# A change to a kernel

A Trainium2 kernel in raw Bass. Each change is traced through the code before it is run; then its result is given, and at the end why.

## The inputs

From the reference program:

~~~python
D_MODEL = 1024
BATCH = 1
SEQ = 2048
DEPTH = 1
CHUNK = 64
POOL_WIDTH = D_MODEL // 2
N_POOL_GROUPS = 4
POOL_GROUP = POOL_WIDTH // N_POOL_GROUPS
POOL_WINDOWS = (2, 4, 8, 16)
CONV_WIDTH = D_MODEL // 2
CONV_K = 3
N_BRANCHES = 2
N_EXPERTS = 64
TOP_K = 8
EXPERT_HIDDEN = 256
SHARED_HIDDEN = 256
ROUTED_SCALE = 2.5
ROW_BLOCK = 128
EPS = 1e-6
IN_COLS = POOL_WIDTH + 3 * CONV_WIDTH + N_BRANCHES * D_MODEL
kernel_name = "hybrid_pool_shortconv_moe_block"
_drawn_inputs = setup_inputs
def setup_inputs(seed: int = 0) -> dict:
    key = jax.random.key(seed)
    ks = jax.random.split(key, 24)
    f32 = jnp.float32
    nrm = lambda k, shape, fan_in: jax.random.normal(k, shape, f32) * (fan_in ** -0.5)
    d = D_MODEL
    return {
        "x": jax.random.normal(ks[0], (BATCH, SEQ, d), f32),
        "g_mix": 1.0 + 0.05 * jax.random.normal(ks[1], (d,), f32),
        "w_in": nrm(ks[2], (d, IN_COLS), d),
        "b_gate": 0.05 * jax.random.normal(ks[3], (N_BRANCHES * d,), f32),
        "w_pool_group": nrm(ks[4], (N_POOL_GROUPS, POOL_GROUP, POOL_GROUP), POOL_GROUP),
        "pool_scale": 1.0 + 0.1 * jax.random.normal(ks[5], (POOL_WIDTH,), f32),
        "w_pool_out": nrm(ks[6], (POOL_WIDTH, d), POOL_WIDTH),
        "conv_w": nrm(ks[7], (CONV_K, CONV_WIDTH), CONV_K),
        "w_conv_out": nrm(ks[8], (CONV_WIDTH, d), CONV_WIDTH),
        "w_o": nrm(ks[9], (d, d), d),
        "g_ffn": 1.0 + 0.05 * jax.random.normal(ks[10], (d,), f32),
        "w_router": nrm(ks[11], (d, N_EXPERTS), d),
        "router_bias": 0.01 * jax.random.normal(ks[12], (N_EXPERTS,), f32),
        "e_gate": nrm(ks[13], (N_EXPERTS, d, EXPERT_HIDDEN), d),
        "e_up": nrm(ks[14], (N_EXPERTS, d, EXPERT_HIDDEN), d),
        "e_down": nrm(ks[15], (N_EXPERTS, EXPERT_HIDDEN, d), EXPERT_HIDDEN),
        "s_gate": nrm(ks[16], (d, SHARED_HIDDEN), d),
        "s_up": nrm(ks[17], (d, SHARED_HIDDEN), d),
        "s_down": nrm(ks[18], (SHARED_HIDDEN, d), SHARED_HIDDEN),
        "g_final": 1.0 + 0.05 * jax.random.normal(ks[19], (d,), f32),
    }
def setup_inputs(seed=0):
    import zlib
    import numpy as np
    out = dict(_drawn_inputs(seed))
    spreads = {}
    factors = {}
    for name, (base, spread) in spreads.items():
        noise = np.random.default_rng([zlib.crc32(name.encode()), seed]).standard_normal(out[name].shape)
        drawn = base * np.exp(spread * noise) if base else spread * noise
        out[name] = __import__('jax').numpy.asarray(drawn.astype(out[name].dtype))
    for name, factor in factors.items():
        out[name] = (out[name] * factor).astype(out[name].dtype)
    return out
~~~

## The kernel

This version passes the check below. Parts that the changes do not touch are left out, as marked.

~~~python
# ... lines 1 to 4 stand in the diff
F32 = mybir.dt.float32
F32R = mybir.dt.float32r
BF16 = mybir.dt.bfloat16
I32 = mybir.dt.int32
U32 = mybir.dt.uint32
ALU = mybir.AluOpType
ACT = mybir.ActivationFunctionType
AX = mybir.AxisListType
P = 128
D = 1024
S = 2048
KD = D // P
T = 512
NCH = S // T
TT = T // P
NT = S // P
G = 4
# ... lines 22 to 24 left out
UNITS = 48
MERGE0, BACK0 = 4 * G, 4 * G + 3 * MT
NE = 64
TOPK = 8
H = 256
# ... lines 30 to 41 stand in the diff
    eng.wait_ge(sem, value)
def carry(eng, marks):
    eng.sem_inc(marks[eng.engine.name], 1)
def ds1(i):
    return bass.ds(i, 1)
# ... lines 47 to 50 left out
def build(nc, x, units, wgroup, pool_scale, conv_w, b_gate, g_mix, g_ffn, g_final, w_router,
# ... lines 52 to 75 stand in the diff
        ident = sb("eye", [P, P])
        tri = sb("triangle", [P, P])
        ones = sb("ones", [P, P])
# ... lines 79 to 88 left out
        wg = sb("wg", [P, G, P])
        wgh = sb("wgh", [P, G, P], F32R)
        wgl = sb("wgl", [P, G, P], F32R)
        raw = sb("raw", [P, 2, D])
# ... lines 93 to 106 left out
        h2 = sb("h2", [P, D])
        h2t = sb("h2t", [P, KD, P])
# ... lines 109 to 118 left out
        cv = sb("cv", [P, 2 + T])
# ... lines 120 to 125 left out
        biased = sb("biased", [P, NE])
        top = sb("top", [P, TOPK])
        idx = sb("idx", [P, TOPK], U32)
        idxf = sb("idxf", [P, TOPK])
        hot = sb("hot", [P, TOPK, NE])
        hotx = win[1][:, 0:TOPK * NE].rearrange("p (k e) -> p k e", k=TOPK)
# ... lines 132 to 158 stand in the diff
        ps_t8 = ps_t[:, :, :].rearrange("p b (k t) -> p (b k) t", t=P)
        ps_a = ctx.enter_context(nc.psum_tensor("ps_a", [P, 512], F32))
# ... lines 161 to 164 left out
        dram_set = sem("dram_set")
# ... lines 166 to 210 left out
        tab_a = sem("tab_a")
# ... lines 212 to 219 stand in the diff
            return bank.rearrange("p (k t) -> p k t", t=P)
# ... lines 221 to 228 left out
        def _(sp):
# ... lines 230 to 237 left out
            for i in range(2):
                sp.dma_start(x2[:, i:i + 1, :], x_chunks[0][:, i:i + 1, :]).then_inc(first_in[i], 16)
                if i == 0:
                    sp.dma_start(gmix[:, :], g_mix).then_inc(gmix_in, 16)
# ... lines 242 to 277 left out
        def _(pool):
# ... lines 279 to 306 left out
            nc.gpsimd.iota(blank[:, :, 0], pattern=[[1, P]], base=S, channel_multiplier=0)
            nc.gpsimd.memset(blank[:, :, 1], 0)
# ... lines 309 to 314 stand in the diff
            carry(pool, marks)
            pool.dma_start(acc[S:S + P, :], h2[:, :]).then_inc(dram_set, 16)
            pool.dma_start(lists[SHARED_LIST * ROWS:, :].rearrange("(p r) two -> p r two", p=P),
                           shared_list[:, :, :]).then_inc(dram_set, 16)
            at = 0
            while at < SHARED_LIST * ROWS:
                parts = min(P, (SHARED_LIST * ROWS - at) // P)
                rows = lists[at:at + parts * P, :].rearrange("(p r) two -> p r two", p=parts)
                last = at + parts * P == SHARED_LIST * ROWS
                pool.dma_start(rows, blank[0:parts, :, :]).then_inc(list_out if last else dram_set, 16)
# ... lines 325 to 330 stand in the diff
                    x_load(c * TT + (TT + 2 + i), i % 2)
            prep(0)
            pool.wait_ge(dram_set, SETS)
# ... lines 334 to 356 left out
            pool.wait_ge(list_out, 16 * TOPK * NT + 16)
# ... lines 358 to 363 stand in the diff
                nc.tensor.matmul(out_, sl, vh, start=first, stop=False)
                nc.tensor.matmul(out_, sh, vl, start=False, stop=False)
                return nc.tensor.matmul(out_, sh, vh, start=False, stop=last)
            def unit(u, k, out_):
                pe.wait_ge(unit_ready, u + 1)
                s = k % 2
                for kd in range(KD):
                    last = three(out_, uh[s][:, kd, :], ul[s][:, kd, :], hh[:, kd, :], hl[:, kd, :],
                                 kd == 0, kd == KD - 1)
                last.then_inc(unit_done, 1)
            def group(c, g):
                pe.wait_ge(pooled_split, c * G + g + 1)
                wait(pe, a_split, c * G + g)
# ... lines 377 to 380 left out
            def turn_x(n, s):
                pe.wait_ge(x_normed, n + 1)
                wait(pe, x_split, n)
# ... lines 384 to 523 left out
            pe.sem_inc(logits_done, 1)
            pe.sem_inc(ranked, 1)
            pe.wait_ge(ident_in_sb, 16)
            for i in range(TT):
                pe.wait_ge(x_normed, i + 1)
                wait(pe, x_split, i - 1)
# ... lines 530 to 532 left out
                last.then_inc(x_turned, 1)
# ... lines 534 to 542 left out
            pe.wait_ge(tab_a, 1)
            nc.tensor.matmul(banks[0][0:NE, 0:1], over[:, 0:NE], nblk[:, :], start=True, stop=True).then_inc(tab_b, 1)
            pe.wait_ge(tab_c, 1)
# ... lines 546 to 551 stand in the diff
                return nc.scalar.activation(dst, src, ACT.Copy, **kw)
            def split_hi(u, k):
# ... lines 554 to 556 left out
                wait(act, unit_done, u - 1)
                copy(uh[s][:, :, :].rearrange("p k n -> p (k n)"), raw[:, s, :]).then_inc(unit_hi, 1)
            def split_next(base, k):
                u = base + k + 2
                if not isinstance(u, int):
                    act.wait_ge(raw_in[k % 2], 8 * base + 16 * (k // 2 + 2))
# ... lines 563 to 567 left out
            def x_high(n, tok):
                act.wait_ge(x_turned, n + 1)
                copy(hh[:, :, tok], ps_t8[:, :, :]).then_inc(x_hi, 1)
            def y_square(i, added, col=YCOL):
                act.wait_ge(x2_added, added)
# ... lines 573 to 698 left out
        def _(dve):
# ... lines 700 to 964 left out
            V.tensor_copy(nblk_i[:, :], total[:, :])
            dve.drain()
# ... lines 967 to 973 stand in the diff
# ... lines 974 to 982 left out
            V.tensor_scalar(over[:, :], iota_j[:, :], bend[:, 0:1], None, ALU.is_ge).then_inc(tab_c, 1)
            dve.wait_ge(tab_d, 1)
            eid_ps, first_ps = banks[1][0:1, 0:NB], banks[2][0:1, 0:NB]
            V.tensor_copy(table[:, 0:NB], eid_ps)
            V.tensor_copy(eid_f[:, :], eid_ps)
# ... lines 988 to 1023 stand in the diff
        hid = sb("hid", [P, H])
# ... lines 1025 to 1045 stand in the diff
        xs_split = sem("xs_split")
# ... lines 1047 to 1053 left out
        y_ready = sem("y_ready")
        y_out = [sem(f"y_out{s}") for s in range(2)]
        acc_in = [sem(f"acc_in{s}") for s in range(2)]
        z_added = sem("z_added")
        z_mean = sem("z_mean")
        z_rstd = sem("z_rstd")
        z_normed = sem("z_normed")
# ... lines 1061 to 1084 stand in the diff
                    src = experts[e] if isinstance(e, int) else experts[ds1(e % (NE + 1))].rearrange(
# ... lines 1086 to 1156 stand in the diff
            n = pairs(pool)
# ... lines 1158 to 1170 stand in the diff
                pool.wait_ge(z_mean, t + 1)
                carry(pool, marks)
# ... lines 1173 to 1176 left out
                at = out_tiles[t] if isinstance(t, int) else out_tiles[ds1(t)].rearrange(
                    "a p d -> p (a d)")
                pool.dma_start(at, y[s][:, :]).then_inc(y_out[s], 16)
            with pool.Fori(0, SHARED_PAIRS) as m:
# ... lines 1181 to 1188 stand in the diff
            for t in (NT - 2, NT - 1):
                finish(t, t % 2)
            last = n + SHARED_PAIRS
# ... lines 1192 to 1198 stand in the diff
            def three(out_, sh, sl, vh, vl, first, last):
# ... lines 1200 to 1226 stand in the diff
                        last = three(ps_gu[s][:, :], xh[s][:, kd, :], xl[s][:, kd, :],
                                     ph_[:, b * 512:(b + 1) * 512], pl_[:, b * 512:(b + 1) * 512],
                                     kd == 0, kd == KD - 1)
# ... lines 1230 to 1245 stand in the diff
            def turn_hidden(j):
                pe.wait_ge(hid_ready, j + 1)
                wait(pe, hid_split, j)
                for kk in range(2):
                    last = nc.tensor.transpose(ps_h[:, kk, :], hid[:, kk * P:(kk + 1) * P], ident[:, :])
                last.then_inc(hid_turned, 1)
# ... lines 1252 to 1281 stand in the diff
            i = n + SHARED_PAIRS
            down(i * 2, 0, NE, NT - 2)
# ... lines 1284 to 1286 left out
        def _(act):
            def copy(dst, src, **kw):
                return nc.scalar.activation(dst, src, ACT.Copy, **kw)
            def pieces_hi(e, lo, hi, j):
                if lo < KP:
                    wait(act, gu_done, j)
                if hi > KP:
                    act.wait_ge(down_done, j + 1)
                for p in range(lo, hi):
                    act.wait_ge(piece_in[p], (e + 1) * 16)
                    at = (e % 2) * PIECES + p
                    dst = wh[:, at, :] if isinstance(at, int) else wh[:, ds1(at), :].rearrange(
                        "q a f -> q (a f)")
                    copy(dst, raw[:, p, :]).then_inc(piece_hi, 1)
# ... lines 1301 to 1307 stand in the diff
                nc.scalar.activation(sg[:, :], ps_gu[s][:, 0:H], ACT.Sigmoid).then_inc(gate_sig, 1)
            def hidden_high(j, s):
# ... lines 1310 to 1329 stand in the diff
                    j = i * 2 + d
# ... lines 1331 to 1345 stand in the diff
                                     accum_out=mean[:, s:s + 1]).then_inc(z_mean, 1)
            with act.Fori(0, SHARED_PAIRS) as m:
# ... lines 1348 to 1360 left out
        def _(dve):
            V = nc.vector
            def pieces_lo(e, lo, hi):
                for p in range(lo, hi):
                    dve.wait_ge(piece_hi, e * PIECES + (p + 1))
                    at = (e % 2) * PIECES + p
# ... lines 1367 to 1375 stand in the diff
                wait(dve, hid_turned, j)
                V.tensor_tensor(hid[:, :], ps_gu[s][:, 0:H], sg[:, :], ALU.mult)
# ... lines 1378 to 1380 left out
            def hidden_low(j, s):
# ... lines 1382 to 1395 stand in the diff
                for d in (1, 2):
                    j = i * 2 + d
# ... lines 1398 to 1413 stand in the diff
                                       in1=gfin[:, :], op0=ALU.mult, op1=ALU.mult
                                       ).then_inc(z_normed, 1)
            with dve.Fori(0, SHARED_PAIRS) as m:
                i = m + n
                for d in (1, 2):
                    s = d % 2
# ... lines 1420 to 1434 stand in the diff
    a = {k: np.asarray(v) for k, v in locals().items()}
    rows = lambda v: np.ascontiguousarray(np.broadcast_to(v.reshape(1, -1), (P, v.size)))
    slices = lambda w: w.reshape(-1, P, w.shape[1]).transpose(1, 0, 2)
# ... lines 1438 to 1441 left out
    units = []
# ... lines 1443 to 1447 left out
    wo = slices(a["w_o"])
    for h in range(2):
# ... lines 1450 to 1457 stand in the diff
    for e in range(NE):
        experts[e] = expert(a["e_gate"][e], a["e_up"][e], a["e_down"][e])
    t = np.arange(HALO)
    inv = np.stack([1.0 / np.minimum(t + 1, w) for w in WINDOWS]).astype(np.float32)
    iotas = np.zeros((3, P, NB), np.float32)
    iotas[0] = 1.0
# ... lines 1464 to 1493 left out
~~~

## The check

Each version is built for the chip and then run in the instruction-level simulator with its race detector on. The run must end, and the outputs must be finite and agree with the reference within bounds. A version can fail by a data race, a semaphore race, a deadlock, NaN or inf, wrong values, a read of memory that it has not written, or a refusal by the build. The simulator fills memory that was never written with NaN and refuses most reads of bytes that still belong to an earlier tile.

## Change 1, to the kernel above

~~~diff
--- before.py
+++ after.py
@@ -1,4 +1,5 @@
 from contextlib import ExitStack
+from typing import NamedTuple
 import numpy as np
 import concourse.bass as bass
 from concourse import mybir
@@ -30,12 +31,19 @@
 SCALE = 2.5
 EPS = 1e-6
 SHARED_BLOCKS = S // P
-NBMAX = S * TOPK // P + NE
-NB = NBMAX + SHARED_BLOCKS + 4
+NBMAX = S * TOPK // P + 2 * NE - 8
+NB = NBMAX + SHARED_BLOCKS + 8
+NBT = (NB + P - 1) // P
+Q = 4
+DQ = D // Q
 ROWS = S
 LISTS = NE + 2
 SHARED_LIST = NE + 1
 PIECES = 6
+class Slots(NamedTuple):
+    quarters: object
+    token: object
+    weight: object
 def wait(eng, sem, value):
     if isinstance(value, int) and value <= 0:
         return
@@ -52,24 +60,29 @@
           router_bias, experts, inv_count, ident, tri, iotas, out):
     acc = nc.dram_tensor("acc", [S + P, D], F32, kind="Internal").ap()
     h2_dram = nc.dram_tensor("h2_dram", [S + P, D], F32, kind="Internal").ap()
+    acc_odd = nc.dram_tensor("acc_odd", [S + P, D], F32, kind="Internal").ap()
     lists = nc.dram_tensor("lists", [LISTS * ROWS, 2], I32, kind="Internal").ap()
     with ExitStack() as ctx:
         def sem(name):
             return ctx.enter_context(nc.semaphore(name))
         marks = {n: sem(f"mark_{n}") for n in ("Pool", "PE", "DVE", "SP", "Activation")}
-        table = ctx.enter_context(nc.sbuf_tensor("table", [1, 3 * NB + 2], I32))
+        table = ctx.enter_context(nc.sbuf_tensor("table", [1, 2 * NB + 2], I32))
+        slots = Slots(ctx.enter_context(nc.sbuf_tensor("slot_quarters", [P, NB, Q], I32)),
+                      ctx.enter_context(nc.sbuf_tensor("slot_token", [P, NB], F32)),
+                      ctx.enter_context(nc.sbuf_tensor("slot_weight", [P, NB], F32)))
         expert_raw = ctx.enter_context(nc.sbuf_tensor("expert_raw", [P, PIECES, D], F32))
         piece_in = [sem(f"piece_in{p}") for p in range(PIECES)]
-        route(nc, sem, marks, table, expert_raw, piece_in, experts, acc, h2_dram, lists, x, units, wgroup, pool_scale, conv_w, b_gate,
-              g_mix, g_ffn, w_router, router_bias, inv_count, ident, tri, iotas)
-        mixture(nc, sem, marks, table, expert_raw, piece_in, acc, h2_dram, lists, experts, ident,
+        route(nc, sem, marks, table, slots, expert_raw, piece_in, experts, acc, acc_odd, h2_dram, lists, x, units,
+              wgroup, pool_scale, conv_w, b_gate, g_mix, g_ffn, w_router, router_bias, inv_count, ident, tri, iotas)
+        mixture(nc, sem, marks, table, slots, expert_raw, piece_in, (acc, acc_odd), h2_dram, experts, ident,
                 g_final, out)
-def route(nc, sem, marks, table, expert_raw, piece_in, experts, acc, h2_dram, lists, x, units, wgroup, pool_scale, conv_w, b_gate,
-          g_mix, g_ffn, w_router, router_bias, inv_count, ident_in, tri_in, iotas):
+def route(nc, sem, marks, table, slots, expert_raw, piece_in, experts, acc, acc_odd, h2_dram, lists, x, units,
+          wgroup, pool_scale, conv_w, b_gate, g_mix, g_ffn, w_router, router_bias, inv_count, ident_in, tri_in, iotas):
     x_tiles = x.rearrange("(n p) d -> n p d", p=P)
     acc_chunks = acc[0:S, :].rearrange("(c i p) d -> c p i d", p=P, i=TT)
     x_chunks = x.rearrange("(c i p) d -> c p i d", p=P, i=TT)
     h2_tiles = h2_dram.rearrange("(n p) d -> n p d", p=P)
+    list_blocks = lists.rearrange("(b p) two -> b (p two)", p=P)
     with ExitStack() as ctx:
         def sb(name, shape, dt=F32):
             return ctx.enter_context(nc.sbuf_tensor(name, shape, dt))
@@ -132,27 +145,32 @@
         mask = sb("mask", [P, NE])
         w8 = sb("w8", [P, TOPK])
         den = sb("den", [P, 1])
-        rank = sb("rank", [P, NE])
+        rank = biased[:, :]
         r8 = sb("r8", [P, TOPK])
         taken = sb("taken", [P, NE])
         total = sb("total", [NE, 1])
         tokid = sb("tokid", [P, NT], I32)
         pay = sb("pay", [P, TOPK, 2], I32)
         dest = sb("dest", [P, TOPK], I32)
-        tail_pay = sb("tail_pay", [P, TT, TOPK, 2], I32)
-        tail_dest = sb("tail_dest", [P, TT, TOPK], I32)
-        blank = sb("blank", [P, P, 2], I32)
-        shared_list = sb("shared_list", [P, S // P, 2], I32)
+        tail_pay = wg[:, 3, 0:2 * TT * TOPK].bitcast(I32).rearrange("p (i k two) -> p i k two", i=TT, two=2)
+        tail_dest = wg[:, 3, 2 * TT * TOPK:3 * TT * TOPK].bitcast(I32).rearrange("p (i k) -> p i k", i=TT)
+        blank = hot[:, 0:4, :].bitcast(I32).rearrange("p k (b two) -> p (k b) two", two=2)
+        shared_list = hot[:, 4, 0:2 * (S // P)].bitcast(I32).rearrange("p (b two) -> p b two", two=2)
         nblk_i = sb("nblk_i", [NE, 1], I32)
         nblk = sb("nblk", [NE, 1])
         bend = sb("bend", [NE, 1])
-        over = sb("over", [NE, NB])
-        eid_f = sb("eid_f", [1, NB])
-        bst_f = sb("bst_f", [1, NB])
-        row_f = sb("row_f", [1, NB])
-        first_f = sb("first_f", [1, NB])
+        over = h2t[0:NE, :, :].rearrange("e k t -> e (k t)")[:, 0:NB]
+        eid_f, bst_f = (raw[0:1, 1, NBT * P + k * NB:NBT * P + (k + 1) * NB] for k in range(2))
+        row_f = wg[0:1, :, :].rearrange("p g t -> p (g t)")[:, 0:NB]
+        first_f = cv[0:1, 0:NB]
         end_i = sb("end_i", [NE, 1], I32)
         odd = sb("odd", [NE, 1])
+        spread = h2t[:, KD - Q:KD, :]
+        row_i = sb("row_i", [P, NBT], I32)
+        block_list = raw[:, 0, 0:NBT * 2 * P].bitcast(I32).rearrange("p (t w) -> p t w", t=NBT)
+        block_tok = raw[:, 1, 0:NBT * P].rearrange("p (t w) -> p t w", t=NBT)
+        part_i = sb("part_i", [P, 1], I32)
+        quarter = sb("quarter", [P, 1])
         banks = [ctx.enter_context(nc.psum_tensor(f"bank{b}", [P, 512], F32)) for b in range(4)]
         ps_t = ctx.enter_context(nc.psum_tensor("ps_t", [P, 2, 512], F32))
         proj = [ps_t[:, 0, :], ps_t[:, 1, :]]
@@ -212,8 +230,16 @@
         tab_b = sem("tab_b")
         tab_c = sem("tab_c")
         tab_d = sem("tab_d")
+        rows_known = sem("rows_known")
+        rows_turned = sem("rows_turned")
+        rows_ready = sem("rows_ready")
+        block_in = [sem(f"block_in{t}") for t in range(NBT)]
+        tok_float = sem("tok_float")
+        tok_turned = sem("tok_turned")
+        tok_ready = sem("tok_ready")
+        tok_spread = sem("tok_spread")
         NCONST = 16 * 12
-        SETS = 16 * 10
+        SETS = 16 * (10 + S // P + 1)
         TAIL_HALVES = [(0, 0), (1, 0), (2, 0), (0, 1), (1, 1), (2, 1), (3, 0), (3, 1)]
         def first_turned(i, half):
             bank = (proj[half] if i % 2 == 0 else banks[half][:, :])
@@ -309,6 +335,7 @@
             nc.gpsimd.iota(shared_list[:, :, 0], pattern=[[1, S // P]], base=0,
                            channel_multiplier=S // P)
             nc.gpsimd.memset(shared_list[:, :, :].bitcast(F32)[:, :, 1], 1.0)
+            nc.gpsimd.iota(part_i[:, :], pattern=[[0, 1]], base=0, channel_multiplier=1)
             nc.gpsimd.iota(tokid[:, :], pattern=[[P, NT]], base=0, channel_multiplier=1
                            ).then_inc(rows_made, 1)
             pool.wait_ge(rows_made, 1)
@@ -325,6 +352,8 @@
                 at += parts * P
             x_norm(TT, TT)
             x_load(TT + 1, 1)
+            for i in range(0, S + P, P):
+                pool.dma_start(acc_odd[i:i + P, :], h2[:, :]).then_inc(dram_set, 16)
             def prep(c):
                 for i in range(TT):
                     x_norm(c * TT + (TT + 1 + i), i + 1)
@@ -358,6 +387,13 @@
             for s in range(2):
                 pool.wait_ge(x_in[s], 16 * (NCH * TT // 2 - 1))
             carry(pool, marks)
+            pool.wait_ge(rows_ready, 1)
+            carry(pool, marks)
+            for t in range(NBT):
+                w = min(P, NB - t * P)
+                nc.gpsimd.indirect_dma_start(
+                    block_list[0:w, t, :], None, list_blocks,
+                    bass.IndirectOffsetOnAxis(ap=row_i[0:w, t:t + 1], axis=0)).then_inc(block_in[t], 16)
         @block.tensor
         def _(pe):
             def three(out_, sh, sl, vh, vl, first, last):
@@ -546,6 +582,26 @@
             nc.tensor.matmul(banks[1][0:1, 0:NB], ones[0:NE, 0:1], over[:, :], start=True, stop=True)
             nc.tensor.matmul(banks[2][0:1, 0:NB], nblk[:, 0:1], over[:, :], start=True, stop=True
                              ).then_inc(tab_d, 1)
+            pe.wait_ge(rows_known, 1)
+            for t in range(NBT):
+                w = min(P, NB - t * P)
+                last = nc.tensor.matmul(banks[3][0:w, t:t + 1], row_f[0:1, t * P:t * P + w], ones[0:1, 0:1],
+                                        start=True, stop=True)
+            last.then_inc(rows_turned, 1)
+            pe.wait_ge(tok_float, 1)
+            for t in range(NBT):
+                w = min(P, NB - t * P)
+                pe.wait_ge(block_in[t], 16)
+                nc.tensor.transpose(proj[0][:, t * P:t * P + w], block_tok[0:w, t, :], ident[0:w, 0:w])
+                last = nc.tensor.transpose(proj[1][:, t * P:t * P + w],
+                                           block_list[0:w, t, :].bitcast(F32).rearrange(
+                                               "b (p two) -> b p two", two=2)[:, :, 1], ident[0:w, 0:w])
+            last.then_inc(tok_turned, 1)
+            pe.wait_ge(tok_ready, 1)
+            for g in range(Q):
+                last = nc.tensor.matmul(banks[g][:, 0:NB], spread[:, g, :], slots.token[:, :],
+                                        start=True, stop=True)
+            last.then_inc(tok_spread, 1)
         @block.scalar
         def _(act):
             def copy(dst, src, **kw):
@@ -967,7 +1023,7 @@
             V.tensor_scalar(nblk_i[:, :], nblk_i[:, :], 7, None, ALU.logical_shift_right)
             V.tensor_tensor(over[:, 0:NE], tri[0:NE, 0:NE], ident[0:NE, 0:NE], ALU.add)
             dve.drain()
-            V.tensor_scalar(nblk[:, :], nblk_i[:, :], 1, None, ALU.max).then_inc(tab_a, 1)
+            V.tensor_scalar(nblk[:, :], nblk_i[:, :], 2, None, ALU.max).then_inc(tab_a, 1)
             dve.wait_ge(tab_b, 1)
             V.tensor_copy(end_i[:, :], banks[0][0:NE, 0:1])
             dve.drain()
@@ -988,36 +1044,64 @@
             V.tensor_tensor(row_f[:, :], iota_j[0:1, :], first_ps, ALU.subtract)
             V.tensor_tensor(first_f[:, :], first_ps, iota_j[0:1, :], ALU.is_equal)
             V.tensor_scalar(over[0:1, :], eid_ps, NE - 0.5, None, ALU.is_lt)
-            V.tensor_copy(table[:, 3 * NB:3 * NB + 1], first_ps[:, NB - 1:NB])
+            V.tensor_copy(table[:, 2 * NB:2 * NB + 1], first_ps[:, NB - 1:NB])
             dve.drain()
             V.scalar_tensor_tensor(out=row_f[:, :], in0=eid_f[:, :], scalar=float(ROWS // P),
                                    in1=row_f[:, :], op0=ALU.mult, op1=ALU.add)
             V.tensor_scalar(eid_f[:, :], eid_f[:, :], 1.0, None, ALU.add)
-            V.tensor_tensor(first_f[:, :], first_f[:, :], over[0:1, :], ALU.mult)
-            V.tensor_scalar(table[:, 3 * NB + 1:3 * NB + 2], table[:, 3 * NB:3 * NB + 1], 1, None,
-                            ALU.logical_shift_right)
             V.tensor_scalar(bst_f[:, :], over[0:1, :], -float(ROWS // P), float(ROWS // P),
                             ALU.mult, ALU.add)
             dve.drain()
-            V.tensor_tensor(table[:, 2 * NB:3 * NB], first_f[:, :], eid_f[:, :], ALU.mult)
             V.tensor_tensor(row_f[:, :], row_f[:, :], bst_f[:, :], ALU.add)
             dve.drain()
-            V.tensor_scalar(table[:, NB:2 * NB], row_f[:, :], float(LISTS * ROWS // P - 1), None, ALU.min)
+            V.tensor_scalar(row_f[:, :], row_f[:, :], float(LISTS * ROWS // P - 1), None, ALU.min
+                            ).then_inc(rows_known, 1)
+            V.tensor_tensor(first_f[:, :], first_f[:, :], over[0:1, :], ALU.mult)
+            V.tensor_scalar(table[:, 2 * NB + 1:2 * NB + 2], table[:, 2 * NB:2 * NB + 1], 1, None,
+                            ALU.logical_shift_right)
             dve.drain()
-def mixture(nc, sem, marks, table, raw, piece_in, acc, h2_dram, lists, experts, ident_in, g_final, out):
-    acc_tiles = acc.rearrange("(n p) d -> n p d", p=P)
+            V.tensor_tensor(table[:, NB:2 * NB], first_f[:, :], eid_f[:, :], ALU.mult)
+            V.tensor_scalar(part_i[:, :], part_i[:, :], 5, None, ALU.logical_shift_right)
+            dve.drain()
+            V.tensor_copy(quarter[:, :], part_i[:, :])
+            for g in range(Q):
+                V.tensor_copy(spread[:, g, :].rearrange("p (q t) -> p q t", q=Q),
+                              ident[:, None, g * (P // Q):(g + 1) * (P // Q)].to_broadcast([P, Q, P // Q]))
+            dve.wait_ge(rows_turned, 1)
+            for t in range(NBT):
+                w = min(P, NB - t * P)
+                last = V.tensor_copy(row_i[0:w, t:t + 1], banks[3][0:w, t:t + 1])
+            last.then_inc(rows_ready, 1)
+            for t in range(NBT):
+                w = min(P, NB - t * P)
+                dve.wait_ge(block_in[t], 16)
+                last = V.tensor_copy(block_tok[0:w, t, :], block_list[0:w, t, :].rearrange(
+                    "b (p two) -> b p two", two=2)[:, :, 0])
+            last.then_inc(tok_float, 1)
+            dve.wait_ge(tok_turned, 1)
+            V.tensor_copy(slots.token[:, :], proj[0][:, 0:NB]).then_inc(tok_ready, 1)
+            V.tensor_copy(slots.weight[:, :], proj[1][:, 0:NB])
+            dve.wait_ge(tok_spread, 1)
+            for g in range(Q):
+                V.tensor_scalar(slots.quarters[:, :, g], banks[g][:, 0:NB], float(Q), quarter[:, 0:1],
+                                ALU.mult, ALU.add)
+            dve.drain()
+def mixture(nc, sem, marks, table, slots, raw, piece_in, accs, h2_dram, experts, ident_in, g_final, out):
+    acc_tiles = [a.rearrange("(n p) d -> n p d", p=P) for a in accs]
     out_tiles = out.rearrange("(n p) d -> n p d", p=P)
-    list_blocks = lists.rearrange("(b p) two -> b p two", p=P)
+    h2_quarters = h2_dram.rearrange("r (q d) -> (r q) d", q=Q)
     KP = KD // 2
+    PQ = P // Q
     with ExitStack() as ctx:
         def sb(name, shape, dt=F32):
             return ctx.enter_context(nc.sbuf_tensor(name, shape, dt))
         ident = sb("eye2", [P, P])
         wh = sb("expert_hi", [P, 2 * PIECES, D], F32R)
         wl = sb("expert_lo", [P, 2 * PIECES, D], F32R)
-        gidx = [sb(f"gidx{s}", [P, 2], I32) for s in range(2)]
-        sidx = [sb(f"sidx{s}", [P, 2], I32) for s in range(2)]
+        gidx = [sb(f"gidx{s}", [P, Q], I32) for s in range(2)]
+        sidx = [sb(f"sidx{s}", [P, 1], I32) for s in range(2)]
         xs = [sb(f"xs{s}", [P, D]) for s in range(2)]
+        xt = [sb(f"xt{s}", [P, D]) for s in range(2)]
         xh = [sb(f"xh{s}", [P, KD, P], F32R) for s in range(2)]
         xl = [sb(f"xl{s}", [P, KD, P], F32R) for s in range(2)]
         sg = sb("sg", [P, H])
@@ -1025,21 +1109,20 @@
         hth = [sb(f"hth{s}", [P, 2, P], F32R) for s in range(2)]
         htl = [sb(f"htl{s}", [P, 2, P], F32R) for s in range(2)]
         y = [sb(f"y{s}", [P, D]) for s in range(2)]
+        odd = [sb(f"odd{s}", [P, D]) for s in range(2)]
         gfin = sb("gfin", [P, D])
         junk = sb("junk2", [P, D], BF16)
         mean = sb("mean2", [P, 2])
         rstd = sb("rstd2", [P, 2])
         minus_half = sb("minus_half2", [P, 1])
-        ps_x = ctx.enter_context(nc.psum_tensor("ps_x", [P, KD, P], F32))
         ps_gu = [ctx.enter_context(nc.psum_tensor(f"ps_gu{s}", [P, 512], F32)) for s in range(2)]
         ps_h = ctx.enter_context(nc.psum_tensor("ps_h", [P, 2, P], F32))
-        ps_y = ctx.enter_context(nc.psum_tensor("ps_y", [P, D], F32))
+        ps_y = [ctx.enter_context(nc.psum_tensor(f"ps_y{s}", [P, D], F32)) for s in range(2)]
         ident_ready = sem("ident_ready")
         gfin_in = sem("gfin_in")
         piece_hi = sem("piece_hi")
         piece_ready = sem("piece_ready")
-        gidx_in = [sem(f"gidx_in{s}") for s in range(2)]
-        sidx_in = [sem(f"sidx_in{s}") for s in range(2)]
+        idx_ready = sem("idx_ready")
         xs_in = [sem(f"xs_in{s}") for s in range(2)]
         xs_turned = sem("xs_turned")
         xs_hi = sem("xs_hi")
@@ -1061,24 +1144,15 @@
         SHARED_PAIRS = SHARED_BLOCKS // 2 - 1
         block = ctx.enter_context(nc.Block())
         def pairs(eng):
-            return eng.value_load(table[0:1, 3 * NB + 1:3 * NB + 2], min_val=NE // 2,
+            return eng.value_load(table[0:1, 2 * NB + 1:2 * NB + 2], min_val=NE,
                                   max_val=NBMAX // 2)
         def expert_of(eng, j):
             at = slice(j, j + 1) if isinstance(j, int) else ds1(j)
             return eng.value_load(table[0:1, at], min_val=0, max_val=NE)
-        def to_split(eng, j):
-            at = bass.ds(j + 2 * NB, 1)
-            return eng.value_load(table[0:1, at], min_val=0, max_val=NE)
+        def opened(eng, j):
+            return eng.value_load(table[0:1, bass.ds(j + NB, 1)], min_val=0, max_val=NE)
         @block.sync
         def _(sp):
-            def list_rows(j):
-                at = slice(NB + j, NB + j + 1) if isinstance(j, int) else bass.ds(j + NB, 1)
-                row = sp.value_load(table[0:1, at], min_val=0, max_val=(LISTS * ROWS // P - 1))
-                return list_blocks[ds1(row)].rearrange("a p two -> p (a two)")
-            def gather_list(j, s):
-                sp.dma_start(gidx[s][:, :], list_rows(j)).then_inc(gidx_in[s], 16)
-            def scatter_list(j, s):
-                sp.dma_start(sidx[s][:, :], list_rows(j)).then_inc(sidx_in[s], 16)
             def load_expert(e):
                 for p in range(PIECES):
                     wait(sp, piece_ready, (e - 1) * PIECES + p + 1)
@@ -1086,71 +1160,50 @@
                         "a p f d -> p (a f) d")
                     sp.dma_start(raw[:, p, :], src[:, p, :]).then_inc(piece_in[p], 16)
             sp.dma_start(ident[:, :], ident_in).then_inc(ident_ready, 16)
-            for j in range(2):
-                gather_list(j, j)
-            for j in range(2):
-                sp.wait_ge(xs_in[j], 16)
-                gather_list(j + 2, j)
-            scatter_list(0, 0)
             load_expert(1)
             sp.dma_start(gfin[:, :], g_final).then_inc(gfin_in, 16)
-            sp.wait_ge(xs_in[0], 32)
-            gather_list(4, 0)
             load_expert(2)
             n = pairs(sp)
             with sp.Fori(0, n) as i:
                 for d in (1, 2):
-                    j = i * 2 + d
-                    s = d % 2
-                    if d == 1:
-                        sp.wait_ge(y_out[1], i * 16 + 16)
-                    else:
-                        sp.wait_ge(y_out[0], i * 16 + 32)
-                    scatter_list(j, s)
-                    sp.wait_ge(xs_in[s], i * 16 + (32 if d == 1 else 48))
-                    gather_list(j + 4, s)
-                    e = to_split(sp, j)
+                    e = opened(sp, i * 2 + d)
                     with sp.If(e > 0):
                         load_expert(e + 1)
-            sp.wait_ge(y_out[0], n * 16 + 16)
-            carry(sp, marks)
-            sp.wait_ge(y_out[1], n * 16 + 16)
-            carry(sp, marks)
-            sp.dma_start(y[0][:, :], acc_tiles[0]).then_inc(acc_in[0], 16)
+            for s in range(2):
+                sp.wait_ge(y_out[s], n * 16 + 16)
+                carry(sp, marks)
+            def load_tile(t, s):
+                at = [a[t] if isinstance(t, int) else a[ds1(t)].rearrange("a p d -> p (a d)")
+                      for a in acc_tiles]
+                sp.dma_start(y[s][:, :], at[0]).then_inc(acc_in[s], 16)
+                sp.dma_start(odd[s][:, :], at[1]).then_inc(acc_in[s], 16)
+            load_tile(0, 0)
             with sp.Fori(0, SHARED_PAIRS) as m:
-                i = m + n
                 for d in (1, 2):
                     s = d % 2
-                    sp.wait_ge(xs_in[s], i * 16 + (32 if d == 1 else 48))
-                    gather_list(i * 2 + (d + 4), s)
-                    sp.wait_ge(y_out[s], i * 16 + 16 * d)
-                    sp.dma_start(y[s][:, :], acc_tiles[ds1(m * 2 + d)].rearrange("a p d -> p (a d)")
-                                 ).then_inc(acc_in[s], 16)
+                    sp.wait_ge(y_out[s], (m + n) * 16 + 16 * d)
+                    load_tile(m * 2 + d, s)
             sp.wait_ge(y_out[1], (n + SHARED_PAIRS) * 16 + 16)
-            sp.dma_start(y[1][:, :], acc_tiles[NT - 1]).then_inc(acc_in[1], 16)
+            load_tile(NT - 1, 1)
             for p in range(PIECES):
                 sp.wait_ge(piece_in[p], 16 * (NE + 2))
-            for s in range(2):
-                sp.wait_ge(sidx_in[s], n * 16 + 16 * (1 - s))
-                carry(sp, marks)
-                sp.wait_ge(gidx_in[s], (n + SHARED_PAIRS) * 16 + (48 if s == 0 else 32))
-                carry(sp, marks)
         @block.gpsimd
         def _(pool):
             def gather(s):
-                nc.gpsimd.indirect_dma_start(
-                    xs[s][:, :], None, h2_dram,
-                    bass.IndirectOffsetOnAxis(ap=gidx[s][:, 0:1], axis=0)).then_inc(xs_in[s], 16)
+                for g in range(Q):
+                    nc.gpsimd.indirect_dma_start(
+                        xs[s][:, g * DQ:(g + 1) * DQ], None, h2_quarters,
+                        bass.IndirectOffsetOnAxis(ap=gidx[s][:, g:g + 1], axis=0)).then_inc(xs_in[s], 16)
             def scatter(s):
                 nc.gpsimd.indirect_dma_start(
-                    acc, bass.IndirectOffsetOnAxis(ap=sidx[s][:, 0:1], axis=0), y[s][:, :], None,
+                    accs[s], bass.IndirectOffsetOnAxis(ap=sidx[s][:, 0:1], axis=0), y[s][:, :], None,
                     compute_op=ALU.add).then_inc(y_out[s], 16)
             nc.gpsimd.memset(minus_half[:, :], -0.5)
-            for j in range(4):
+            for j in range(6):
                 if j == 2:
                     for s in range(2):
                         pool.dma_start(y[s][:, 0:P], h2_dram[S:S + P, 0:P]).then_inc(y_out[s], 16)
-                pool.wait_ge(gidx_in[j % 2], 16 * (j // 2 + 1))
+                pool.wait_ge(idx_ready, j + 1)
                 if j >= 2:
                     pool.wait_ge(xs_turned, j - 1)
                 gather(j % 2)
@@ -1158,13 +1211,12 @@
             with pool.Fori(0, n) as i:
                 for d in (1, 2):
                     s = d % 2
-                    pool.wait_ge(gidx_in[1 - s], i * 16 + 48)
-                    pool.wait_ge(xs_turned, i * 2 + (d + 2))
+                    pool.wait_ge(idx_ready, i * 2 + (d + 6))
+                    pool.wait_ge(xs_turned, i * 2 + (d + 4))
                     carry(pool, marks)
                     gather(1 - s)
-                    pool.wait_ge(y_ready, i * 2 + (d + 1))
-                    pool.wait_ge(sidx_in[1 - s], i * 16 + 16)
-                    pool.wait_ge(y_out[s], i * 16 + 16 * d)
+                    pool.wait_ge(y_ready, i * 2 + (d + 2))
+                    pool.wait_ge(y_out[1 - s], i * 16 + 16)
                     carry(pool, marks)
                     scatter(1 - s)
             def finish(t, s):
@@ -1181,8 +1233,8 @@
                 i = m + n
                 for d in (1, 2):
                     s = d % 2
-                    pool.wait_ge(gidx_in[1 - s], i * 16 + 48)
-                    pool.wait_ge(xs_turned, i * 2 + (d + 2))
+                    pool.wait_ge(idx_ready, i * 2 + (d + 6))
+                    pool.wait_ge(xs_turned, i * 2 + (d + 4))
                     carry(pool, marks)
                     gather(1 - s)
                     finish(m * 2 + (d - 1), 1 - s)
@@ -1192,7 +1244,7 @@
             for s in range(2):
                 pool.wait_ge(y_out[s], n * 16 + 16 * (1 + NT // 2))
                 carry(pool, marks)
-                pool.wait_ge(xs_in[s], last * 16 + 32)
+                pool.wait_ge(xs_in[s], last * 64 + (192 if s == 0 else 128))
                 carry(pool, marks)
         @block.tensor
         def _(pe):
@@ -1200,27 +1252,19 @@
                 nc.tensor.matmul(out_, sl, vh, start=first, stop=False)
                 nc.tensor.matmul(out_, sh, vl, start=False, stop=False)
                 return nc.tensor.matmul(out_, sh, vh, start=False, stop=last)
-            def turn(j, s, filled):
-                pe.wait_ge(xs_in[s], filled)
-                wait(pe, xs_split, j)
-                for kd in range(KD):
-                    last = nc.tensor.transpose(ps_x[:, kd, :], xs[s][:, kd * P:(kd + 1) * P],
-                                               ident[:, :])
-                last.then_inc(xs_turned, 1)
             def piece(slot, p):
                 if isinstance(slot, int):
                     return wh[:, slot * PIECES + p, :], wl[:, slot * PIECES + p, :]
                 return tuple(w[:, ds1(slot * PIECES + p), :].rearrange("q a f -> q (a f)")
                              for w in (wh, wl))
-            def gate_up(j, s, e, by_piece=False):
+            def gate_up(j, s, e):
                 pe.wait_ge(xs_split, j + 1)
                 wait(pe, hid_ready, j - 1)
-                if not by_piece:
-                    pe.wait_ge(piece_ready, e * PIECES + KP)
                 slot = e % 2
                 for p in range(KP):
-                    if by_piece:
-                        pe.wait_ge(piece_ready, e * PIECES + p + 1)
+                    if p in (0, KP - 1) or isinstance(j, int) and j == 0:
+                        ready = p + 1 if isinstance(j, int) and j == 0 or p else KP - 1
+                        pe.wait_ge(piece_ready, e * PIECES + ready)
                     ph_, pl_ = piece(slot, p)
                     for b in range(2):
                         kd = 2 * p + b
@@ -1230,16 +1274,17 @@
                 last.then_inc(gu_done, 1)
             def down(j, s, e, shared=None):
                 pe.wait_ge(hid_split, j + 1)
-                if shared is not None:
+                if shared is None:
+                    pe.wait_ge(y_ready, j + 1)
+                else:
+                    pe.wait_ge(y_ready, n * 2 + (1 + s))
                     pe.wait_ge(z_added, shared + 1)
-                if shared is None or not isinstance(shared, int):
-                    pe.wait_ge(y_ready, (j if shared is None else n * 2) + 1)
                 pe.wait_ge(piece_ready, e * PIECES + PIECES)
                 slot = e % 2
                 for kk in range(2):
                     ph_, pl_ = piece(slot, KP + kk)
                     for b in range(2):
-                        last = three(ps_y[:, b * 512:(b + 1) * 512], hth[s][:, kk, :],
+                        last = three(ps_y[s][:, b * 512:(b + 1) * 512], hth[s][:, kk, :],
                                      htl[s][:, kk, :], ph_[:, b * 512:(b + 1) * 512],
                                      pl_[:, b * 512:(b + 1) * 512], kk == 0, kk == 1)
                 last.then_inc(down_done, 1)
@@ -1252,30 +1297,23 @@
             pe.wait_ge(ident_ready, 16)
             pe.sem_inc(down_done, 1)
             n = pairs(pe)
-            turn(0, 0, 16)
-            turn(1, 1, 16)
-            gate_up(0, 0, 0, True)
-            turn(2, 0, 32)
+            gate_up(0, 0, 0)
             turn_hidden(0)
             gate_up(1, 1, expert_of(pe, 1))
             with pe.Fori(0, n) as i:
                 e0, e2 = expert_of(pe, i * 2), expert_of(pe, i * 2 + 2)
-                turn(i * 2 + 3, 1, i * 16 + 32)
                 down(i * 2, 0, e0)
                 turn_hidden(i * 2 + 1)
                 gate_up(i * 2 + 2, 0, e2)
                 e1, e3 = expert_of(pe, i * 2 + 1), expert_of(pe, i * 2 + 3)
-                turn(i * 2 + 4, 0, i * 16 + 48)
                 down(i * 2 + 1, 1, e1)
                 turn_hidden(i * 2 + 2)
                 gate_up(i * 2 + 3, 1, e3)
             with pe.Fori(0, SHARED_PAIRS) as m:
                 i = m + n
-                turn(i * 2 + 3, 1, i * 16 + 32)
                 down(i * 2, 0, NE, m * 2)
                 turn_hidden(i * 2 + 1)
                 gate_up(i * 2 + 2, 0, NE)
-                turn(i * 2 + 4, 0, i * 16 + 48)
                 down(i * 2 + 1, 1, NE, m * 2 + 1)
                 turn_hidden(i * 2 + 2)
                 gate_up(i * 2 + 3, 1, NE)
@@ -1301,7 +1339,7 @@
             def x_high(j, s):
                 act.wait_ge(xs_turned, j + 1)
                 wait(act, gu_done, j - 1)
-                copy(xh[s][:, :, :], ps_x[:, :, :]).then_inc(xs_hi, 1)
+                copy(xh[s][:, :, :].rearrange("p k t -> p (k t)"), xt[s][:, :]).then_inc(xs_hi, 1)
             def gate_sigmoid(j, s):
                 act.wait_ge(gu_done, j + 1)
                 wait(act, hid_ready, j)
@@ -1310,20 +1348,19 @@
                 act.wait_ge(hid_turned, j + 1)
                 act.wait_ge(down_done, j)
                 copy(hth[s][:, :, :], ps_h[:, :, :]).then_inc(hid_hi, 1)
-            def output(j, s, listed, added):
+            def output(j, s, added):
                 act.wait_ge(down_done, j + 2)
-                act.wait_ge(sidx_in[s], listed)
                 act.wait_ge(y_out[s], added)
-                copy(y[s][:, :], ps_y[:, :], scale=sidx[s][:, :].bitcast(F32)[:, 1:2]
-                     ).then_inc(y_ready, 1)
-            act.sem_inc(y_ready, 1)
+                copy(sidx[s][:, :], slots.token[:, ds1(j)])
+                copy(y[s][:, :], ps_y[s][:, :], scale=slots.weight[:, ds1(j)]).then_inc(y_ready, 1)
+            act.sem_inc(y_ready, 2)
             pieces_hi(0, 0, PIECES, 0)
             x_high(0, 0)
             x_high(1, 1)
             gate_sigmoid(0, 0)
             x_high(2, 0)
-            pieces_hi(1, 0, PIECES, 0)
             hidden_high(0, 0)
+            pieces_hi(1, 0, 3, 0)
             n = pairs(act)
             with act.Fori(0, n) as i:
                 for d in (1, 2):
@@ -1331,15 +1368,18 @@
                     s = d % 2
                     gate_sigmoid(j, s)
                     x_high(j + 2, s)
-                    e = to_split(act, j)
+                    before = opened(act, j - 1)
+                    with act.If(before > 0):
+                        pieces_hi(before, 3, KP, j)
+                    hidden_high(j, s)
+                    output(j - 1, 1 - s, i * 16 + 16)
+                    with act.If(before > 0):
+                        pieces_hi(before, KP, PIECES, j - 1)
+                    e = opened(act, j)
                     with act.If(e > 0):
-                        pieces_hi(e, 0, KP, j)
-                    output(j - 1, 1 - s, i * 16 + 16, i * 16 + 16)
-                    hidden_high(j, s)
-                    with act.If(e > 0):
-                        pieces_hi(e, KP, PIECES, j)
+                        pieces_hi(e, 0, 3, j)
             def square(t, s):
-                act.wait_ge(z_added, t + 2)
+                act.wait_ge(z_added, t + 3)
                 carry(act, marks)
                 act.drain()
                 nc.scalar.activation(junk[:, :], y[s][:, :], ACT.Square, scale=float(D) ** -0.5,
@@ -1367,9 +1407,18 @@
                     h_, l_ = (w[:, at, :] if isinstance(at, int) else w[:, ds1(at), :].rearrange(
                         "q a f -> q (a f)") for w in (wh, wl))
                     V.tensor_tensor(l_, raw[:, p, :], h_, ALU.subtract).then_inc(piece_ready, 1)
+            def x_turn(j, s, filled):
+                dve.wait_ge(xs_in[s], filled)
+                V.transpose(xt[s][:, :].rearrange("p (k g t) -> p g k t", k=KD, g=Q),
+                            xs[s][:, :].rearrange("p (g k t) -> p g k t", g=Q, k=KD)).then_inc(xs_turned, 1)
+            def x_index(j, s):
+                at = slots.quarters[:, j, :] if isinstance(j, int) else slots.quarters[
+                    :, ds1(j), :].rearrange("p a q -> p (a q)")
+                V.tensor_copy(gidx[s][:, :], at).then_inc(idx_ready, 1)
             def x_low(j, s):
                 dve.wait_ge(xs_hi, j + 1)
-                V.tensor_tensor(xl[s][:, :, :], ps_x[:, :, :], xh[s][:, :, :], ALU.subtract
+                V.tensor_tensor(xl[s][:, :, :].rearrange("p k t -> p (k t)"), xt[s][:, :],
+                                xh[s][:, :, :].rearrange("p k t -> p (k t)"), ALU.subtract
                                 ).then_inc(xs_split, 1)
             def hidden(j, s):
                 dve.wait_ge(gate_sig, j + 1)
@@ -1382,14 +1431,24 @@
                 dve.wait_ge(hid_hi, j + 1)
                 V.tensor_tensor(htl[s][:, :, :], ps_h[:, :, :], hth[s][:, :, :], ALU.subtract
                                 ).then_inc(hid_split, 1)
-            dve.sem_inc(z_added, 1)
+            dve.sem_inc(z_added, 2)
+            x_index(0, 0)
+            x_index(1, 1)
             pieces_lo(0, 0, PIECES)
+            x_turn(0, 0, 64)
+            x_index(2, 0)
             x_low(0, 0)
+            x_turn(1, 1, 64)
+            x_index(3, 1)
             x_low(1, 1)
+            x_turn(2, 0, 128)
+            x_index(4, 0)
             hidden(0, 0)
             x_low(2, 0)
-            pieces_lo(1, 0, PIECES)
             hidden_low(0, 0)
+            x_turn(3, 1, 128)
+            x_index(5, 1)
+            pieces_lo(1, 0, 3)
             dve.wait_ge(gfin_in, 16)
             n = pairs(dve)
             with dve.Fori(0, n) as i:
@@ -1398,16 +1457,23 @@
                     s = d % 2
                     hidden(j, s)
                     x_low(j + 2, s)
-                    e = to_split(dve, j)
+                    before = opened(dve, j - 1)
+                    with dve.If(before > 0):
+                        pieces_lo(before, 3, KP)
+                    hidden_low(j, s)
+                    x_turn(j + 3, 1 - s, i * 64 + (192 if d == 1 else 192))
+                    x_index(j + 5, 1 - s)
+                    with dve.If(before > 0):
+                        pieces_lo(before, KP, PIECES)
+                    e = opened(dve, j)
                     with dve.If(e > 0):
-                        pieces_lo(e, 0, KP)
-                    hidden_low(j, s)
-                    with dve.If(e > 0):
-                        pieces_lo(e, KP, PIECES)
+                        pieces_lo(e, 0, 3)
             def add_tile(t, s, j, loaded):
                 dve.wait_ge(acc_in[s], loaded)
+                V.tensor_tensor(y[s][:, :], y[s][:, :], odd[s][:, :], ALU.add)
+                dve.drain()
                 dve.wait_ge(down_done, j + 2)
-                V.tensor_tensor(y[s][:, :], y[s][:, :], ps_y[:, :], ALU.add).then_inc(z_added, 1)
+                V.tensor_tensor(y[s][:, :], y[s][:, :], ps_y[s][:, :], ALU.add).then_inc(z_added, 1)
             def scale_tile(t, s):
                 dve.wait_ge(z_rstd, t + 1)
                 V.scalar_tensor_tensor(out=y[s][:, :], in0=y[s][:, :], scalar=rstd[:, s:s + 1],
@@ -1420,15 +1486,17 @@
                     t = m * 2 + (d - 1)
                     hidden(i * 2 + d, s)
                     x_low(i * 2 + (d + 2), s)
-                    add_tile(t, 1 - s, i * 2 + (d - 1), m * 16 + 16)
+                    add_tile(t, 1 - s, i * 2 + (d - 1), m * 32 + 32)
                     hidden_low(i * 2 + d, s)
+                    x_turn(i * 2 + (d + 3), 1 - s, i * 64 + 192)
+                    x_index(i * 2 + (d + 5), 1 - s)
                     scale_tile(t, 1 - s)
             j = (n + SHARED_PAIRS) * 2
             hidden(j + 1, 1)
-            add_tile(NT - 2, 0, j, 8 * NT)
+            add_tile(NT - 2, 0, j, 16 * NT)
             hidden_low(j + 1, 1)
             scale_tile(NT - 2, 0)
-            add_tile(NT - 1, 1, j + 1, 8 * NT)
+            add_tile(NT - 1, 1, j + 1, 16 * NT)
             scale_tile(NT - 1, 1)
 def lay_out(x, g_mix, w_in, b_gate, w_pool_group, pool_scale, w_pool_out, conv_w, w_conv_out, w_o,
             g_ffn, w_router, router_bias, e_gate, e_up, e_down, s_gate, s_up, s_down, g_final):
@@ -1450,8 +1518,10 @@
         for v in range(4):
             units.append(wo[:, 2 * v:2 * v + 2, h * 512:(h + 1) * 512])
     units = np.stack([u.reshape(P, D) for u in units])
+    def quarters(w):
+        return w.reshape(Q, KD, P // Q, w.shape[1]).transpose(0, 2, 1, 3).reshape(P, KD, w.shape[1])
     def expert(gate, up, down):
-        gu = np.concatenate([slices(gate), slices(up)], axis=2).reshape(P, KD // 2, D)
+        gu = np.concatenate([quarters(gate), quarters(up)], axis=2).reshape(P, KD // 2, D)
         return np.concatenate([gu, slices(down)], axis=1)
     experts = np.empty((NE + 1, P, PIECES, D), np.float32)
     experts[NE] = expert(a["s_gate"], a["s_up"], a["s_down"])
~~~

### Trace

1. Hunks in order.
   - Constants: `NBMAX` 192 to 248, `NB` 212 to 272, `NBT` 3, `Q` 4, `DQ` 256.
   - Top level: `acc_odd` in DRAM, `table` of 546 words, three `slots` tensors.
   - Route buffers become views: `rank` on `biased`; `tail_pay`, `tail_dest` and `row_f` on `wg`; `blank` and `shared_list` on `hot`; `over` and `spread` on `h2t`; `eid_f`, `bst_f`, `block_list` and `block_tok` on `raw`; `first_f` on `cv`.
   - Route: Pool zeroes `acc_odd`; in the tail it gathers list blocks, and PE and DVE turn tokens and weights and build `slots`. `SETS` changes, and each expert gets at least 2 blocks.
   - Mixture: list DMAs go, quarter-row gathers arrive, DVE transposes into `xt`, `ps_y` is doubled, the accumulator is split in two, piece conversion is rescheduled, `odd` tiles are added, final waits change.
   - Layout: `quarters` orders the gate and up weights.

2. Do the views overlap while live? `eid_f` is `raw` slot 1 columns 384:656, `bst_f` 656:928, `block_tok` 0:384, `block_list` slot 0 columns 0:768. `row_f` is flat 0:272 of `wg`; `tail_pay` is 384:448 and `tail_dest` 448:480. `over` ends at column 272 of `h2t`, and `spread` starts at 512. All are disjoint. `blank` uses 256 words of `hot`, `shared_list` 32 in row 4.

3. Is `hot` overwritten while the blank DMAs read it? 133120 rows give eight DMAs of 128 parts and one of 16. Eight, plus the shared list and the `acc` tail, make 10 on `dram_set`; `range(0, 2176, 128)` adds 17, which matches `SETS`. The ninth blank DMA increments `list_out`. DVE's first `hot` write and its waits are left out, so this stays undecided. The uses of `biased` and `cv` are left out too.

4. Block bound. The worst case with at least 2 blocks each is eight experts near 1921 assignments with 14 extra blocks, plus one with 6: 128 + 118 = 246, below 248. The largest index is 2n+14+5 = 267 at n = 124, below 272.

5. Route tail order. The last `row_f` write increments `rows_known`; PE turns it into `banks[3]`; DVE writes `row_i` and increments `rows_ready`. Pool gathers after having waited for all of `list_out`. Widths are 128, 128 and 16. `block_in[t]` guards both readers, and `tok_float` guards `block_tok`. `quarter` is written before the DVE instructions whose increments lead through PE to `tok_spread`. Separate columns with `start=True` clear only bits, not data, as the Trainium skill's PSUM page says. Closed.

6. Does the quarter gather give the right layout? With m = (q,t), `spread[:, g, m]` selects token g·32+t, so the index is 4·token+q. After 32×32 block transposes, `xt[(q,c), k, tok]` is h2[tok, q·256+k·32+c]. `quarters` reshapes w to (q,k,c) and transposes to (q,c,k): the same row. The Trainium skill's VectorE page limits this transpose to 32×32 blocks, which is what the layout uses. Closed.

7. Gather pacing. Iteration j = 2i+d gathers block j+5 into slot 1-s. It waits `idx_ready` j+6 and `xs_turned` j+4, so block j+3 is turned. DVE turns j+3 after 64i+192: for d=1, slot 0 has seen blocks 0, 2 .. 2i+4, which is i+3 gathers; for d=2, slot 1 has seen 1 .. 2i+5, also i+3. `x_index(j+5)` follows the wait for gather j+3, so `gidx` is free. `xt[1-s]` is free because `x_low(j+2)` waited `xs_hi` j+3.

8. Pieces. At the first block of k, opened is k+1; SP loads k+2, ACT and DVE convert pieces 0..2 of k+1, and the next block converts 3, 4, 5. With two blocks per expert at least, "before" and "e" are never both positive. Pieces 0..3 wait `gu_done` j; pieces 4 and 5 wait `down_done` j, so expert k-1 is finished in both. PE's gate_up of block J+2 needs piece 3, converted in iteration J+1 before `hidden_low`, with no wait on that gate_up. No cycle. The loads are experts 0..65, which is `16 * (NE + 2)`.

9. Outputs. `y_ready` starts at 2. `down(j)` waits j+1, so output j-2 has read `ps_y[s]`. Pool waits j+2 before scattering block j-1, and `y_out` i·16+16 orders scatters into the same accumulator. Shared: 2n+1+s covers outputs 2n-2 and 2n-1. `z_added` starts at 2, `square` waits t+3. `acc_in` rises 32 per tile: m·32+32, and 8·32 = 256 = `16 * NT` at the end. `sidx` is written before the `y` copy that increments `y_ready`. All close.

10. Space. PSUM holds 2 + 1 + 4 = 7 banks. Mixture SBUF: 33288 shared bytes plus 160316 is 193604, below about 212,800. The route total cannot be formed; its visible net growth is a few hundred bytes.

11. End of the kernel. Which gathers does anything wait for? The prologue `for j in range(6)` puts 3 in each slot: 192 on `xs_in[0]` and 192 on `xs_in[1]`. Each of the n pairs and 7 shared pairs adds 64 to each. With last = n+7, both totals are last·64+192. The line is `pool.wait_ge(xs_in[s], last * 64 + (192 if s == 0 else 128))`. Slot 0 is exact; slot 1 is 64 short.

12. Does another wait cover it? DVE's last slot-1 turn is m=6, d=2: (last-1)·64+192 = last·64+128. `hidden(j + 1, 1)` and the final tiles do not touch `xs_in`. The last four slot-1 gathers, issued at d=2 of the last shared pair, are therefore covered by no `wait_ge` on `xs_in[1]`. Pool's value was already reached before they were issued, so the wait itself does not cover their increments.

13. Did the old kernel leave such a tail? Its prologue had 2 gathers per slot and its total last·16+32 equals the old wait in both slots. Its `gidx_in` waits of 48 and 32 match 3 and 2 loads exactly, and SP waits even for the unused `piece_in` load. Here up to 64 increments on `xs_in[1]`, and the write of `xs[1]`, are not covered by the final `xs_in[1]` wait and may be unordered with release of the semaphore. The Trainium skill's DMA page says only the full count means that all data landed.

14. Weighing. Arithmetic, layout, slot reuse, piece schedule and space close where visible. The `hot` aliasing is possible but rests on omitted lines. The slot-1 shortfall is certain on every schedule, though it damages no output; whether it is reported depends on the detector treating increments past the last wait as unordered. The likeliest failure is a semaphore race on `xs_in[1]` at the end; otherwise the version passes.

Verdict before the run: it fails with a semaphore race (chance of passing: 42 in 100).

### Result

The version passed the check. It also gave the right result on a Trainium2 chip.

## Why change 1 passed

A near version failed with a data race:

~~~text
RaceCondition: Single-core race (core 0)
READ(gidx0) without proper synchronization with prior op WRITE(gidx0) which is DVE instruction #1062, but this READ is only synchronized with DVE instructions through #1061.
Prior Instruction I-7765 : DVE TensorCopy out=[dt.int32@gidx0_set:[[4, 128], [1, 4]]] in=[dt.int32@slot_quarters_set:R[DVE_tmp_7772][[1088, 128], [1, 4]]]  update:S[idx_ready]++1
[cut]
~~~

From that version to this one:

~~~diff
--- before.py
+++ after.py
@@ -1200,5 +1200,5 @@
                     compute_op=ALU.add).then_inc(y_out[s], 16)
             nc.gpsimd.memset(minus_half[:, :], -0.5)
-            for j in range(5):
+            for j in range(6):
                 if j == 2:
                     for s in range(2):
@@ -1212,5 +1212,5 @@
                 for d in (1, 2):
                     s = d % 2
-                    pool.wait_ge(idx_ready, i * 2 + (d + 5))
+                    pool.wait_ge(idx_ready, i * 2 + (d + 6))
                     pool.wait_ge(xs_turned, i * 2 + (d + 4))
                     carry(pool, marks)
@@ -1234,5 +1234,5 @@
                 for d in (1, 2):
                     s = d % 2
-                    pool.wait_ge(idx_ready, i * 2 + (d + 5))
+                    pool.wait_ge(idx_ready, i * 2 + (d + 6))
                     pool.wait_ge(xs_turned, i * 2 + (d + 4))
                     carry(pool, marks)
~~~

The easiest break is the index handshake for the gathers. In pair-loop iteration j = 2i+d, Pool's `gather(1 - s)` reads the index of block j+5. DVE writes it with `x_index(j + 5, 1 - s)`, the (j+6)th increment of `idx_ready`, directly after `x_turn(j + 3, ...)`. `pool.wait_ge(idx_ready, i * 2 + (d + 6))` is exactly j+6, and `for j in range(6)` issues blocks 0 to 5 first, so the loop starts at block 6 in slot 0.

The near version waited for j+5. Its wait on `xs_turned`, `i * 2 + (d + 4)`, orders Pool only after `x_turn`, one DVE instruction before the copy. The message says the same: the read of `gidx0` is synchronized through #1061, while #1062 is the TensorCopy that updates `idx_ready`. The likely reader is the first d = 1 gather of the pair loop; the printed part does not name it. With `range(5)`, block 5 was also never gathered before the loop. By count, DVE's turn of block 5 would then wait for 192 on `xs_in[1]` while Pool waits for that turn (not run).

The rule, from the message and the code: the wait must cover the very write that the gather reads.

The trace in hindsight. Step 14 went wrong, resting on steps 11 to 13. The count is right: `last * 64 + (192 if s == 0 else 128)` is 64 short for slot 1, and the passing version still has it. The value fits five prologue gathers. Step 13 then assumed that increments arriving after the last wait form a semaphore race.

The printed code shows no victim. Steps 11 and 12 had found that no later `wait_ge` needs the last increments of `xs_in[1]`, and `hidden(j + 1, 1)` and the final tiles never read `xs[1]`. The threshold is reached by the earlier gathers alone, since `xs_turned` already orders Pool after them, so the late increments cannot satisfy a wait that needed others. No clear or reuse of the semaphore is printed either. The skill's rule that only the full count means landed data does not by itself make the short final wait here a race.

Step 7 had already closed the real risk with j+6, but step 14 did not name it as the riskiest access.

To carry over. When a prologue of a gather pipeline is deepened, recount each wait against the ordinal of the index write that the gather reads, since a neighbouring semaphore may stop one instruction short. Before calling a short final wait a race with the increments that it misses, check whether they are ordered after the wait or after the increments that it counted; they race with it only when they are ordered after neither, and this does not show that anything waits for them.
